# A change to a kernel

A Trainium2 kernel in Tile for eight cores. Each change is traced through the code before it is run; then its result is given, and at the end why.

## The inputs

From the reference program:

~~~python
D_MODEL = 1024
BATCH = 1
SEQ = 1024
DEPTH = 2
D_MIX = D_MODEL
CONV_WIDTH = D_MIX // 4
CONV_GROUPS = 4
CONV_K = 31
MLA_HEADS = 8
MLA_NOPE = 64
MLA_ROPE = 32
MLA_QK = MLA_NOPE + MLA_ROPE
MLA_V = 64
MLA_WIDTH = MLA_HEADS * MLA_V
Q_LORA = 768
KV_LORA = 256
ROPE_THETA = 10000.0
Q_BLOCK = 128
SG_WIDTH = D_MIX - CONV_WIDTH - MLA_WIDTH
SG_HEADS = 4
SG_HEAD_DIM = SG_WIDTH // SG_HEADS
SG_CHUNK = 128
IN_SIZES = (CONV_WIDTH, CONV_WIDTH, CONV_WIDTH,
            Q_LORA, KV_LORA, MLA_ROPE, MLA_WIDTH,
            SG_WIDTH, SG_WIDTH, SG_WIDTH)
IN_COLS = 3 * CONV_WIDTH + Q_LORA + KV_LORA + MLA_ROPE + MLA_WIDTH + 3 * SG_WIDTH
EPS = 1e-6
kernel_name = 'hybrid_conv_mla_sgu_parallel_heads'
_drawn_inputs = setup_float32
def setup_float32(seed: int = 0) -> dict:
    key = jax.random.key(0)
    ks = jax.random.split(key, 24)
    f32 = jnp.float32
    def nrm(k, shape, scale):
        return jax.random.normal(k, shape, f32) * scale
    def gain(k, shape):
        return 1.0 + 0.02 * jax.random.normal(k, shape, f32)
    L = DEPTH
    return {
        'x': jax.random.normal(ks[0], (BATCH, SEQ, D_MODEL), f32),
        'norm_g': gain(ks[1], (L, D_MODEL)),
        'w_in': nrm(ks[2], (L, D_MODEL, IN_COLS), D_MODEL ** -0.5),
        'conv_w': nrm(ks[3], (L, CONV_K, CONV_WIDTH), CONV_K ** -0.5),
        'conv_b': nrm(ks[4], (L, CONV_WIDTH), 0.01),
        'conv_ln_g': gain(ks[5], (L, CONV_WIDTH)),
        'conv_ln_b': nrm(ks[6], (L, CONV_WIDTH), 0.01),
        'conv_pw_w': nrm(ks[7], (L, CONV_WIDTH, CONV_WIDTH), CONV_WIDTH ** -0.5),
        'conv_pw_b': nrm(ks[8], (L, CONV_WIDTH), 0.01),
        'q_norm_g': gain(ks[9], (L, Q_LORA)),
        'w_uq': nrm(ks[10], (L, Q_LORA, MLA_HEADS * MLA_QK), Q_LORA ** -0.5),
        'kv_norm_g': gain(ks[11], (L, KV_LORA)),
        'w_ukv': nrm(ks[12], (L, KV_LORA, MLA_HEADS * (MLA_NOPE + MLA_V)), KV_LORA ** -0.5),
        'qk_q_g': gain(ks[13], (L, MLA_QK)),
        'qk_k_g': gain(ks[14], (L, MLA_QK)),
        'sg_ln_g': gain(ks[15], (L, SG_WIDTH)),
        'sg_ln_b': nrm(ks[16], (L, SG_WIDTH), 0.01),
        'sg_w': nrm(ks[17], (L, SG_HEADS, SG_CHUNK, SG_CHUNK), SG_CHUNK ** -0.5),
        'sg_b': 1.0 + nrm(ks[18], (L, SG_HEADS, SG_CHUNK), 0.1),
        'branch_norm_g': gain(ks[19], (L, D_MIX)),
        'w_out': nrm(ks[20], (L, D_MIX, D_MODEL), D_MIX ** -0.5),
    }
def setup_float32(seed=0):
    import zlib
    import numpy as np
    out = dict(_drawn_inputs(seed))
    spreads = {}
    factors = {'conv_b': 5.094,
     'conv_ln_g': 4.318,
     'conv_ln_b': 8.0,
     'conv_pw_b': 5.572,
     'q_norm_g': 4.163,
     'qk_q_g': 4.172,
     'qk_k_g': 4.588,
     'sg_ln_g': 8.0,
     'sg_ln_b': 27.406,
     'branch_norm_g': 2.699}
    for name, (base, spread) in spreads.items():
        noise = np.random.default_rng([zlib.crc32(name.encode()), seed]).standard_normal(out[name].shape)
        drawn = base * np.exp(spread * noise) if base else spread * noise
        out[name] = __import__('jax').numpy.asarray(drawn.astype(out[name].dtype))
    for name, factor in factors.items():
        out[name] = (out[name] * factor).astype(out[name].dtype)
    return out
def setup_inputs():
    return {k: jnp.asarray(v).astype(jnp.bfloat16) for k, v in setup_float32(0).items()}
~~~

## The kernel

This version passes the check below. Parts that the changes do not touch are left out, as marked.

~~~python
import math
import numpy as np
import ml_dtypes
from concourse import mybir
import concourse.bass as bass
from concourse.replica_groups import get_dma_mask_from_physical, logical_to_physical_core_id
from concourse.libnrt import PhysicalAddress
BF = mybir.dt.bfloat16
HF = mybir.dt.float16
F32 = mybir.dt.float32
AF = mybir.ActivationFunctionType
ALU = mybir.AluOpType
AX = mybir.AxisListType
# ... lines 14 to 16 left out
T = 128
# ... lines 18 to 20 left out
def _tables():
# ... lines 22 to 24 left out
    cs = np.concatenate([np.cos(ang), np.sin(ang)], axis=1).astype(np.float32)
    ident = np.eye(128, dtype=np.float32)
    i = np.arange(128)
    mq = np.where(i[None, :] <= i[:, None], 0.0, NEG)
    mk = np.where(i[:, None] <= i[None, :], 0.0, NEG)
    tri = (i[:, None] <= i[None, :]).astype(np.float32)
    cb = np.concatenate([ident, mq, mk, tri], axis=1).astype(ml_dtypes.bfloat16)
    blk = np.zeros((4, 256), np.float32)
# ... lines 33 to 41 stand in the diff
    blk_d = nc.inline_tensor(blk_np, name="const_blk")
    pid_sp = nc.sync.partition_id()
    pid_v = nc.vector.partition_id()
    import contextlib
    with contextlib.ExitStack() as es:
        cp = es.enter_context(tc.sbuf_pool(name="const", bufs=1))
        wp = es.enter_context(tc.sbuf_pool(name="wts", bufs=1))
        ap = es.enter_context(tc.sbuf_pool(name="act", bufs=1))
        sp = es.enter_context(tc.sbuf_pool(name="small", bufs=2))
        pp = es.enter_context(tc.psum_pool(name="ps", bufs=1))
        _n = [0]
        def ps(tag, shape=(128, 512), dt=F32):
            _n[0] += 1
            return pp.tile(list(shape), dt, tag=tag, bufs=1 if tag == "PV" else 2, name=f"{tag}{_n[0]}")
        def fl(lane, shape=(128, 512), dt=F32):
            _n[0] += 1
            return pp.tile(list(shape), dt, tag=f"fl{lane}" if lane < 2 else "tp", bufs=1, name=f"fl{_n[0]}")
        def tp(shape=(128, 1024), dt=HF):
            _n[0] += 1
            return pp.tile(list(shape), dt, tag="tp", bufs=1, name=f"tp{_n[0]}")
        def sm(n=1, dt=F32):
            _n[0] += 1
            return sp.tile([128, n], dt, bufs=1, name=f"sm{_n[0]}")
        x_sb = ap.tile([128, 1024], BF, tag="xbf", name="x_in")
# ... lines 66 to 71 left out
        last, gate = [], [None]
        DATA = mybir.DependencyInfo(mybir.DependencyClass.Sync, mybir.DependencyReason.DATA)
        def wload(out, in_):
# ... lines 75 to 77 left out
            if gate[0] is not None:
                tc.add_manual_dep(d.ins, gate[0].ins.name, DATA, reason="gate")
# ... lines 80 to 90 left out
        def load(l, *names):
            w = W[l]
            for nm in names:
                if nm == "kv":
                    w["kv"] = win(l, "wkv", 1536, 288)
                elif nm.startswith("cq"):
                    w[nm] = win(l, "w" + nm, 768 + 256 * int(nm[2]), 256)
                elif nm == "ukv":
                    w["ukv"] = wp.tile([128, 2, 1024], BF, tag="wukv", name=f"wukv_{l}")
                    wload(w["ukv"][:], ins["w_ukv"][l].rearrange("(k p) n -> p k n", p=128))
                elif nm == "uq":
                    w["uq"] = wp.tile([128, 6, 768], BF, tag="wuq", name=f"wuq_{l}")
                    for s in range(2):
                        wload(w["uq"][:, :, 384 * s:384 * s + 384],
                              ins["w_uq"][l, :, 384 * s:384 * s + 384].rearrange("(k p) n -> p k n", p=128))
                elif nm == "pw":
                    w["pw"] = wp.tile([128, 2, 256], BF, tag="wpw", name=f"wpw_{l}")
                    wload(w["pw"][:], ins["conv_pw_w"][l].rearrange("(k p) n -> p k n", p=128))
                elif nm == "out":
                    w["out"] = wp.tile([128, 8, 1024], BF, tag="wout", name=f"wout_{l}")
                    for k0, k1 in ((0, 2), (6, 8), (2, 4), (4, 6)):
                        wload(w["out"][:, k0:k1], ins["w_out"][l, k0 * 128:k1 * 128].rearrange("(k p) n -> p k n", p=128))
                else:
                    c0, n, sp_ = {"aag": (0, 512, 2), "uv": (2336, 512, 2), "zc": (512, 256, 1), "zs": (2848, 256, 1),
                                  "zm": (1824, 512, 2)}[nm]
                    w[nm] = win(l, "w" + nm, c0, n, sp_)
# ... lines 117 to 135 left out
        for j, nm in enumerate(("qk_q_g", "qk_k_g")):
# ... lines 137 to 144 left out
        for j, nm in enumerate(("sg_ln_g", "sg_ln_b")):
            nc.sync.dma_start(out=sgl[:, j], in_=ins[nm][:, :].unsqueeze(0).to_broadcast([128, 2, 256]))
        cbias = cp.tile([1, 2, 2, 256], BF, name="cbias")
        for j, nm in enumerate(("conv_b", "conv_pw_b")):
            nc.sync.dma_start(out=cbias[:, j], in_=ins[nm][:, :].unsqueeze(0))
        S.preload_act_table_set("natural_log_exp_and_others")
        idh = cp.tile([128, 128], HF, name="idh")
        V.tensor_copy(idh[:], ident)
        eps = cp.tile([128, 1], F32, name="eps")
# ... lines 154 to 162 left out
        qsc = [cp.tile([128, 1], F32, name=f"qsc{l}") for l in range(2)]
        gbc = [cp.tile([128, 16, 128], HF, name=f"gbc{l}") for l in range(2)]
        wT = cp.tile([128, 8, 128], BF, name="wT")
# ... lines 166 to 198 left out
        def prep_w(lane):
            wt = fl(lane, (128, 8, 128), BF)
            for h in range(8):
                PE.transpose(wt[:, h, :], sgw[:, h, :], ident)
            V.tensor_tensor(out=wT[:], in0=wt[:], in1=tri.unsqueeze(1).to_broadcast([128, 8, 128]), op=ALU.mult)
        def diag_tt(l, c, k0, k1, eng):
            sc = glc[:, 62 * l:62 * l + 62].rearrange("p (k c) -> p c k", c=2)[:, c, k0:k1]
            return eng.tensor_tensor(out=diags[l][:, c, k0:k1, :], in0=ident.unsqueeze(1).to_broadcast([128, k1 - k0, 128]),
                              in1=sc.unsqueeze(2).to_broadcast([128, k1 - k0, 128]), op=ALU.mult)
        def rs(in_, n, scale, outs_):
            L = sm(n)
            S.activation(L[:], in_, AF.Ln, bias=eps[:], scale=scale)
            res = []
            for m, b in outs_:
                o = sm(n)
                if b is None:
                    S.activation(o[:], L[:], AF.Exp, scale=m)
                else:
                    S.activation(o[:], L[:], AF.Exp, scale=m, bias=b)
                res.append(o)
            return L, res
# ... lines 220 to 231 stand in the diff
        V.memset(qsrc[96:128], 0.0)
        V.memset(kvsrc[96:128, :, 0:128], 0.0)
        V.memset(kvsrc[96:97, :, 0:128], 1.0)
        def spin(n):
            d = ps("S", (128, 512))
            for _ in range(n):
                PE.matmul(d[:, 0:128], ones[:], ones[:], start=True, stop=True)
        def a2a(dst, src, stream, pat="R p S f -> S p R f", rep=False):
            with tc.collective(replica_groups=GROUPS, shared_outs=[dst], sems=1, stream=stream) as cc:
                (recv,) = cc.sems
                kw = {"repeat": pat} if rep else {"rearrange": pat}
                inc = cc.remote_dma_broadcast_einops(dst, src, remote_sem=recv, **kw)
                cc.wait_inc(recv, inc, acquire=[dst])
                return cc.last_trigger
        ORD = mybir.DependencyInfo(mybir.DependencyClass.NoSync, mybir.DependencyReason.DATA)
        def pool_after(insts, trig):
            for x in insts:
                tc.add_manual_dep(x.ins, trig.ins.name, ORD, reason="pool order")
        pool_jobs = []
        class St:
# ... lines 252 to 308 stand in the diff
                G.memset(hs[:], 0.0)
                G.tensor_copy(out=hs[:, :, 0:30], in_=z.ub[:, :, 128:158])
# ... lines 311 to 316 stand in the diff
                    for c in range(2):
                        for k in range(0, 31, 4):
                            a.append(diag_tt(1, c, k, min(k + 4, 31), G))
                    pool_after(a, z.htrig)
# ... lines 321 to 465 stand in the diff
            for n in range(2):
                for k in range(4 * n, 4 * n + 4):
                    PE.transpose(xt[:, k, :], x_cur[:, k * 128:(k + 1) * 128], ident if l == 0 else idh)
                V.tensor_tensor(out=hT[:, 4 * n:4 * n + 4], in0=xt[:, 4 * n:4 * n + 4],
                                in1=tok_bc(gla[:, 4 * n:4 * n + 4], 4, 128) if l == 0 else gbc[l][:, 4 * n:4 * n + 4],
                                op=ALU.mult)
            L = sm()
            S.activation(L[:], ssx[:], AF.Ln, bias=eps[:], scale=1.0 / 1024)
            S.activation(rstd[:], L[:], AF.Exp, scale=-0.5)
            S.activation(rstd2[:], L[:], AF.Exp, scale=-1.0)
            V.tensor_scalar(out=nhL[:], in0=L[:], scalar1=-0.5, scalar2=None, op0=ALU.mult)
# ... lines 477 to 483 stand in the diff
                    PE.matmul(pk[:, c * 128:(c + 1) * 128], w["kv"][:, k, c * 128:(c + 1) * 128], hT[:, k, :],
                              start=(k == 0), stop=(k == 7))
            for k in range(8):
                PE.matmul(pk[:, 256:288], hT[:, k, :], w["kv"][:, k, 256:288], start=(k == 0), stop=(k == 7))
            ckg = ap.tile([128, 2, 128], HF, tag="ckg", name=f"ckg{l}")
            cks = ap.tile([128, 2, 128], HF, tag="cks", name=f"cks{l}")
            krss, krj = sm(), sm(32)
            kr, krt, krr = sm(32), sm(32), sm(32)
            V.tensor_tensor(out=ckg[:], in0=pk[:, 0:256].rearrange("p (a b)->p a b", a=2),
                            in1=tok_bc(gla[:, 28 + 2 * l:30 + 2 * l], 2, 128), op=ALU.mult)
            S.activation(cks[:].rearrange("p a b -> p (a b)"), pk[:, 0:256], AF.Square, scale=1.0 / 16)
            S.activation(krr[:], pk[:, 256:288], AF.Copy)
            S.activation(krj[:], krr[:], AF.Square, accum_out=krss[:])
            def kr_ev(E):
                V.tensor_tensor(out=krb[:], in0=krss[:], in1=rstd2[:], op=ALU.mult)
                E.tensor_tensor(out=krt[:, 0:16], in0=krr[:, 16:32], in1=rt[l][:, 3, 0:16], op=ALU.mult)
                E.tensor_tensor(out=krt[:, 16:32], in0=krr[:, 0:16], in1=rt[l][:, 3, 16:32], op=ALU.mult)
# ... lines 501 to 504 left out
                pq = ps("T", (128, 3, 128))
# ... lines 506 to 523 left out
            pkn = ps("S", (128, 8, 64))
            pv = ps("S", (128, 8, 64))
            uk = w["ukv"][:].rearrange("p k (h d) -> p k h d", h=8)
            Lkv, lnskv, skv, skv2 = sm(), sm(), sm(), sm()
# ... lines 528 to 540 left out
            def k_b():
                V.tensor_scalar(out=ssk[:], in0=kss[:], scalar1=skv2[:], scalar2=krb[:], op0=ALU.mult, op1=ALU.add)
                _, f_ = rs(ssk[:], 8, 1.0 / 96, [(-0.5, lnskv[:]), (-0.5, nhL[:])])
# ... lines 544 to 549 left out
            def k_t():
                ptk = tp((128, 8, 128))
                for h in range(8):
                    PE.transpose(ptk[0:96, h, :], kf[:, h, :], idh)
                return ptk
            kvd = ap.tile([128, 8, 256], HF, tag="kvd", name=f"kvd{l}")
            G.memset(kvd[:, :, 192:193], 1.0)
            lnsq, Lq, sq2 = sm(), sm(), sm()
            def q_s():
                for k in range(6):
                    PE.matmul(pk[:, 401:402], cqs[:, k, :], ones[:, 0:1], start=(k == 0), stop=(k == 5))
                S.activation(Lq[:], pk[:, 401:402], AF.Ln, bias=eps[:], scale=rstd2[:])
                V.tensor_scalar(out=lnsq[:], in0=Lq[:], scalar1=-0.5, scalar2=nhL[:], op0=ALU.mult, op1=ALU.add)
                S.activation(sq2[:], lnsq[:], AF.Exp, scale=2.0)
# ... lines 564 to 568 left out
            k_s()
            kr_ev(V if l == 0 else G)
            cq_mm(1)
            k_b()
            sq1 = cq_ev(1)
# ... lines 574 to 580 stand in the diff
            qss = sm(8)
            pqs = []
            def hb(t, a, b):
                return t[:, a:b].unsqueeze(1).to_broadcast([128, 4, b - a])
            def q_mm(i):
                pq = ps("T", (128, 4, 96))
                for k in range(6):
                    PE.matmul(pq[:], cqg[:, k, :], w["uq"][:, k, 384 * i:384 * i + 384], start=(k == 0), stop=(k == 5))
                pqs.append(pq)
            def q_sq(i):
                qsq = ap.tile([128, 4, 96], F32, tag="qsq", bufs=2, name=f"qsq{l}{i}")
                S.activation(qsq[:], pqs[i][:], AF.Square, scale=96.0 ** -0.5)
                V.tensor_reduce(out=qss[:, 4 * i:4 * i + 4], in_=qsq[:], axis=AX.X, op=ALU.add)
            def q_n():
                _, (fq,) = rs(qss[:], 8, sq2[:], [(-0.5, lnsq[:])])
                for i in range(2):
                    sl = slice(4 * i, 4 * i + 4)
                    V.tensor_tensor(out=qf[:, sl], in0=pqs[i][:], in1=tok_bc(fq[:, sl], 4, 96), op=ALU.mult)
            def q_r(i, E):
                sl = slice(4 * i, 4 * i + 4)
                E.tensor_tensor(out=t2[:, sl, 0:16], in0=qf[:, sl, 80:96], in1=hb(rtb[l][:, 1, :], 0, 16), op=ALU.mult)
                E.tensor_tensor(out=t2[:, sl, 16:32], in0=qf[:, sl, 64:80], in1=hb(rtb[l][:, 1, :], 16, 32), op=ALU.mult)
                E.tensor_tensor(out=qf[:, sl, 64:96], in0=qf[:, sl, 64:96], in1=hb(rtb[l][:, 0, :], 0, 32), op=ALU.mult)
# ... lines 604 to 677 stand in the diff
                        o = st[:, (j - 4 * t) * 128:(j - 4 * t + 1) * 128]
# ... lines 679 to 716 stand in the diff
            ssm = sm()
            S.activation(junk[:, 512:1024], ym[:], AF.Square, accum_out=ssm[:])
            _, (r_m,) = rs(ssm[:], 1, 1.0 / 512, [(-0.5, None)])
            pym = tp((128, 8, 128))
            for c in range(4):
                PE.transpose(pym[:, c, :], ym[:, c * 128:(c + 1) * 128], idh)
            V.tensor_tensor(out=z.yT[:, 2:6], in0=pym[:, 0:4], in1=gbc[l][:, 10:14], op=ALU.mult)
            xn = ap.tile([128, 1024], HF if l == 0 else BF, tag="xf" if l == 0 else "xbf", name=f"xn{l}")
            for n in range(2):
                po = ps("S")
                for j, k in enumerate(range(2, 6)):
                    PE.matmul(po[:], z.yT[:, k, :], w["out"][:, k, n * 512:(n + 1) * 512], start=(j == 0), stop=(j == 3))
# ... lines 729 to 738 stand in the diff
            prep_a()
            prep_c()
            prep_r(0)
# ... lines 742 to 749 stand in the diff
            for arm in tc.SwitchCoreId([ET.Pool], n=256):
                r = arm.logical % 8
                base = arm.logical - r
                phys = [logical_to_physical_core_id(base + i, arm.node_id_4) for i in range(8)]
                masks = [get_dma_mask_from_physical(p, phys[0]) for p in phys]
                pa = PhysicalAddress.from_phys(phys[0], node_id=arm.node_id_4)
                for n in range(2):
                    cc.remote_dma(xg[n][:, r, :], xo[:, n * 512:(n + 1) * 512], remote_sem=cc.sems[n], pid=pa.pnc,
# ... lines 758 to 762 left out
~~~

## The check

Each version is built for the chip and then run in the instruction-level simulator with its race detector on. The run must end, and the outputs must be finite and agree with the reference within bounds. A version can fail by a data race, a semaphore race, a deadlock, NaN or inf, wrong values, a read of memory that it has not written, or a refusal by the build. The simulator fills memory that was never written with NaN and refuses most reads of bytes that still belong to an earlier tile. Tile gives a tile its slot at its first write; tiles of one tag take their slots in the order in which the code first writes them, while other ready work may be reordered; a deadlock over slots is found when the kernel is built.

## Change 1, to the kernel above

~~~diff
--- before.py
+++ after.py
@@ -33,9 +33,76 @@
     for g in range(4):
         blk[g, g * 64:(g + 1) * 64] = 1.0
     return cs, cb, blk.astype(ml_dtypes.bfloat16)
+class Clock:
+    def __init__(self):
+        self.reset()
+    def reset(self):
+        self.free, self.cur, self.eng = {"P": 0.0, "V": 0.0, "A": 0.0}, 0.0, None
+    def use(self, eng, cost):
+        hop = 0.0 if self.eng in (None, "P") and eng == "P" else (0.1 if eng == self.eng else 0.2)
+        self.cur = max(self.free[eng], self.cur + hop) + cost
+        self.free[eng], self.eng = self.cur, eng
+class Timed:
+    def __init__(self, eng, key, clock):
+        self._e, self._k, self._c = eng, key, clock
+    def __getattr__(self, name):
+        f = getattr(self._e, name)
+        if name in ("dma_start", "preload_act_table_set", "partition_id"):
+            return f
+        def call(*a, **k):
+            r = f(*a, **k)
+            o = k.get("out", a[0] if a else None)
+            if name in ("tensor_reduce", "bn_stats"):
+                o = k.get("in_", a[1] if len(a) > 1 else o)
+            n = 1
+            for d in o.shape[1:]:
+                n *= d
+            self._c.use(self._k, {"P": 0.02 + 0.00045 * n, "V": 0.08 + 0.00104 * n, "A": 0.09 + 0.00083 * n}[self._k])
+            return r
+        return call
+class Plan:
+    def __init__(self, clock):
+        self.c, self.ev, self.jobs = clock, {}, []
+    def start(self, lane, bonus=0.0, first=0.0):
+        j = [list(lane), None, None, None, first, bonus]
+        self.jobs.append(j)
+        self._next(j)
+    def mark(self, name, delay=0.0):
+        self.ev[name] = self.c.cur + delay
+    def _next(self, j):
+        while True:
+            if j[1] is None:
+                if not j[0]:
+                    self.jobs.remove(j)
+                    return
+                j[3], j[1] = j[0].pop(0)
+            try:
+                d = next(j[1])
+                j[2] = (d,) if isinstance(d, str) else d
+                return
+            except StopIteration:
+                self.ev[j[3]] = self.c.cur
+                j[1] = None
+    def run(self, until=None):
+        while self.jobs and (until is None or until not in self.ev):
+            best = None
+            for j in self.jobs:
+                eng, deps = j[2][0], j[2][1:]
+                if any(d not in self.ev for d in deps):
+                    continue
+                rdy = max([j[4]] + [self.ev[d] for d in deps]) + 0.2
+                t = max(self.c.free[eng], rdy)
+                key = t - j[5]
+                if best is None or key < best[0]:
+                    best = (key, j, rdy)
+            _, j, rdy = best
+            self.c.cur, self.c.eng = rdy, None
+            self._next(j)
+            j[4] = self.c.cur
 def kernel(tc, ins, outs):
     nc = tc.nc
-    V, S, G, PE = nc.vector, nc.scalar, nc.gpsimd, nc.tensor
+    plan_clock = Clock()
+    V, S, G, PE = Timed(nc.vector, "V", plan_clock), Timed(nc.scalar, "A", plan_clock), nc.gpsimd, Timed(nc.tensor, "P", plan_clock)
     cs_np, cb_np, blk_np = _tables()
     cs_d = nc.inline_tensor(cs_np, name="rope_cs")
     cb_d = nc.inline_tensor(cb_np, name="const_bf")
@@ -220,12 +287,12 @@
         def sigm(in_, n, scale, lane):
             _n[0] += 1
             e = ap.tile([128, n], F32, tag=f"sg{n}_{lane}", name=f"sg{_n[0]}")
+            yield "A"
             S.activation(e[:], in_, AF.Exp, scale=scale)
-            yield
+            yield "A"
             S.activation(e[:], e[:], AF.Ln, bias=1.0)
-            yield
+            yield "A"
             S.activation(e[:], e[:], AF.Exp, scale=-1.0)
-            yield
             return e
         kvsrc = ap.tile([128, 8, 192], HF, name="kvsrc")
         qsrc = ap.tile([128, 8, 128], HF, name="qsrc")
@@ -252,57 +319,33 @@
             pass
         def tok_bc(ap_, n, m):
             return ap_.unsqueeze(2).to_broadcast([128, n, m])
-        class Lanes:
-            def __init__(self, n=3):
-                self.pending, self.active, self.done, self.pos = [[] for _ in range(n)], [None] * n, set(), 0
-            def add(self, lane, name, gen, start=0):
-                self.pending[lane].append((name, gen, start))
-            def tick(self, n=1, lanes=(0, 1, 2)):
-                for _ in range(n):
-                    for i in lanes:
-                        if self.active[i] is None and self.pending[i] and self.pending[i][0][2] <= self.pos:
-                            name, gen, _s = self.pending[i].pop(0)
-                            self.active[i] = (name, gen(i))
-                        if self.active[i] is not None:
-                            try:
-                                next(self.active[i][1])
-                            except StopIteration:
-                                self.done.add(self.active[i][0])
-                                self.active[i] = None
-            def until(self, *names):
-                while not all(n in self.done for n in names):
-                    yield
-            def finish(self):
-                self.pos = 1000
-                while any(self.pending) or any(a is not None for a in self.active):
-                    self.tick()
-        def layer(l, x_cur, plan):
+        def layer(l, x_cur, lanes):
             w = W[l]
             z = St()
-            bg = Lanes()
-            tick = bg.tick
+            plan = Plan(plan_clock)
             hT = ap.tile([128, 8, 128], HF, tag="hT", name=f"hT{l}")
             junk = ap.tile([128, 1024], BF, tag="junk", name=f"junk{l}")
             z.yT = ap.tile([128, 8, 128], HF, tag="yT", name=f"yT{l}")
             z.xp = ap.tile([128, 1024], F32, tag="xp", name=f"xp{l}")
             rstd, rstd2, nhL, nrstd = sm(), sm(), sm(), sm()
             def proj(p, nm, c0=0, step=2):
-                n = w[nm].shape[2]
                 for k in range(8):
+                    if k % step == 0:
+                        yield ("P", "w:" + nm)
+                    n = w[nm].shape[2]
                     PE.matmul(p[:, c0:c0 + n], hT[:, k, :], w[nm][:, k, :], start=(k == 0), stop=(k == 7))
-                    if k % step == step - 1:
-                        yield
             def f_aag(i):
                 pa = fl(i)
                 yield from proj(pa, "aag")
                 sa = yield from sigm(pa[:, 256:512], 256, nrstd[:], i)
+                yield "V"
                 u = ap.tile([128, 256], HF, tag="u", name=f"u{l}")
                 V.scalar_tensor_tensor(out=u[:], in0=pa[:, 0:256], scalar=rstd[:], in1=sa[:], op0=ALU.mult, op1=ALU.mult)
-                yield
+                yield "P"
                 put = fl(i, (128, 8, 128), HF)
                 for c in range(2):
                     PE.transpose(put[:, c, :], u[:, c * 128:(c + 1) * 128], idh)
-                yield
+                yield "V"
                 z.ub = ap.tile([128, 2, 160], HF, tag="ub", name=f"ub{l}")
                 V.tensor_copy(z.ub[:, :, 30:158], put[:, 0:2, :])
                 hs = ap.tile([128, 2, 32], HF, tag="hs", name=f"hs{l}")
@@ -311,6 +354,7 @@
                 z.hd = ap.tile([128, 9, 64], HF, tag="hd", name=f"hd{l}")
                 G.memset(z.hd[:, 0, :], 0.0)
                 z.htrig = a2a(z.hd[:, 1:9, :], hs[:].rearrange("p a b -> p (a b)"), f"h{l}", pat="R p f -> S p R f", rep=True)
+                plan.mark("halo", 2.8)
                 if l == 0:
                     a = [bc_in(0, 1)]
                     a += [bc_in(1, 1), bc_in(1, 0)] + prep_r(1)
@@ -321,145 +365,157 @@
             def f_uv(i):
                 puv = fl(i)
                 yield from proj(puv, "uv")
+                yield "A"
                 gsq = ap.tile([128, 512], F32, tag="gsq", name=f"gsq{l}")
                 S.activation(gsq[:], puv[:], AF.Square, scale=rstd[:])
-                yield
+                yield "V"
                 V.tensor_scalar(out=gsq[:], in0=gsq[:], scalar1=2 * 0.7978845608 * 0.044715, scalar2=2 * 0.7978845608,
                                 op0=ALU.mult, op1=ALU.add)
+                yield "V"
                 V.scalar_tensor_tensor(out=gsq[:], in0=puv[:], scalar=rstd[:], in1=gsq[:], op0=ALU.mult, op1=ALU.mult)
-                yield
                 sg = yield from sigm(gsq[:], 512, -1.0, i)
+                yield "V"
                 z.gu = ap.tile([128, 512], F32, tag="gu", name=f"gu{l}")
                 V.scalar_tensor_tensor(out=z.gu[:, 256:512], in0=puv[:, 256:512], scalar=rstd[:], in1=sg[:, 256:512],
                                        op0=ALU.mult, op1=ALU.mult)
+                yield "V"
                 bn, mv = sm(6), sm(2)
                 V.bn_stats(bn[:], z.gu[:, 256:512])
+                yield "V"
                 V.bn_aggr(mv[:], bn[:])
-                yield
-                _, (rsg,) = rs(mv[:, 1:2], 1, 1.0, [(-0.5, None)])
+                yield "A"
+                L_ = sm()
+                S.activation(L_[:], mv[:, 1:2], AF.Ln, bias=eps[:])
+                yield "A"
+                rsg = sm()
+                S.activation(rsg[:], L_[:], AF.Exp, scale=-0.5)
+                yield "V"
                 V.scalar_tensor_tensor(out=z.gu[:, 0:256], in0=puv[:, 0:256], scalar=rstd[:], in1=sg[:, 0:256],
                                        op0=ALU.mult, op1=ALU.mult)
-                yield
+                yield "V"
                 z.vn = ap.tile([128, 256], HF, tag="vn", name=f"vn{l}")
                 V.tensor_scalar(out=z.vn[:], in0=z.gu[:, 256:512], scalar1=mv[:, 0:1], scalar2=rsg[:],
                                 op0=ALU.subtract, op1=ALU.mult)
-                yield
+                yield "V"
                 V.tensor_tensor(out=z.vn[:], in0=z.vn[:], in1=sgl[:, 0, l], op=ALU.mult)
+                yield "V"
                 V.tensor_tensor(out=z.vn[:], in0=z.vn[:], in1=sgl[:, 1, l], op=ALU.add)
             def f_zz(i):
                 pz = fl(i)
                 yield from proj(pz, "zc", 0, 4)
                 yield from proj(pz, "zs", 256, 4)
                 sz = yield from sigm(pz[:], 512, nrstd[:], i)
+                yield "V"
                 z.gz = ap.tile([128, 512], HF, tag="gz", name=f"gz{l}")
                 V.scalar_tensor_tensor(out=z.gz[:], in0=pz[:], scalar=rstd[:], in1=sz[:], op0=ALU.mult, op1=ALU.mult)
             def f_zm(i):
                 pzm = fl(i)
                 yield from proj(pzm, "zm")
                 szm = yield from sigm(pzm[:], 512, nrstd[:], i)
+                yield "V"
                 z.gm = ap.tile([128, 512], HF, tag="gm", name=f"gm{l}")
                 V.scalar_tensor_tensor(out=z.gm[:], in0=pzm[:], scalar=rstd[:], in1=szm[:], op0=ALU.mult, op1=ALU.mult)
+            def norm_rows(y, n, j0, tag):
+                yield "A"
+                ss, L_, r_ = sm(), sm(), sm()
+                S.activation(junk[:, j0:j0 + n], y[:], AF.Square, accum_out=ss[:])
+                yield "A"
+                S.activation(L_[:], ss[:], AF.Ln, bias=eps[:], scale=1.0 / n)
+                yield "A"
+                S.activation(r_[:], L_[:], AF.Exp, scale=-0.5)
+                yield "V"
+                yn = ap.tile([128, n], HF, tag=tag, name=f"{tag}{l}")
+                V.tensor_scalar(out=yn[:], in0=y[:], scalar1=r_[:], scalar2=None, op0=ALU.mult)
+                return yn
             def f_mix(i):
-                yield from bg.until("uv", "zz")
+                yield ("V", "uv", "zz")
                 V.tensor_tensor(out=z.gu[:, 0:256], in0=z.gu[:, 0:256], in1=z.gz[:, 256:512], op=ALU.mult)
+                yield ("P", "wT")
                 pmx = fl(i)
                 PE.matmul(pmx[:, 0:256], sgb[:, l, :], blk[:, :], start=True, stop=False)
                 for h in range(4):
                     PE.matmul(pmx[:, h * 64:(h + 1) * 64], wT[:, 4 * l + h, :], z.vn[:, h * 64:(h + 1) * 64], start=False, stop=(h == 3))
-                yield
-                yield
+                yield "V"
                 ys = ap.tile([128, 256], F32, tag="ys", name=f"ys{l}")
                 V.tensor_tensor(out=ys[:], in0=z.gu[:, 0:256], in1=pmx[:, 0:256], op=ALU.mult)
-                yield
-                sss = sm()
-                S.activation(junk[:, 0:256], ys[:], AF.Square, accum_out=sss[:])
-                yield
-                _, (r_s,) = rs(sss[:], 1, 1.0 / 256, [(-0.5, None)])
-                yield
-                ysn = ap.tile([128, 256], HF, tag="ysn", name=f"ysn{l}")
-                V.tensor_scalar(out=ysn[:], in0=ys[:], scalar1=r_s[:], scalar2=None, op0=ALU.mult)
-                yield
+                ysn = yield from norm_rows(ys, 256, 0, "ysn")
+                yield "P"
                 pys = fl(i, (128, 8, 128), HF)
                 for c in range(2):
                     PE.transpose(pys[:, c, :], ysn[:, c * 128:(c + 1) * 128], idh)
-                yield
+                yield "V"
                 V.tensor_tensor(out=z.yT[:, 6:8], in0=pys[:, 0:2], in1=gbc[l][:, 14:16], op=ALU.mult)
             def f_conv(i):
+                yield ("V", "halo")
                 V.tensor_copy(z.ub[:, :, 0:30],
                               z.hd[:, bass.ds(pid_v, 1), :].rearrange("p o (a b) -> p (o a) b", a=2)[:, :, 0:30])
-                yield
                 dg = diags[l]
                 pcv = fl(i)
                 for c in range(2):
                     o = pcv[:, c * 128:(c + 1) * 128]
                     for k in range(31):
+                        if k % 8 == 0:
+                            yield "P"
                         PE.matmul(o, z.ub[:, c, k:k + 128], dg[:, c, k, :], start=(k == 0), stop=False)
-                        if k % 16 == 15:
-                            yield
                     PE.matmul(o, ones[0:1, :], cbias[:, 0, l, c * 128:(c + 1) * 128], start=False, stop=True)
-                    yield
                 bn2, mv2 = sm(6), sm(2)
+                yield "V"
                 V.bn_stats(bn2[:], pcv[:, 0:256])
+                yield "V"
                 V.bn_aggr(mv2[:], bn2[:])
-                yield
-                _, (rcl,) = rs(mv2[:, 1:2], 1, 1.0, [(-0.5, None)])
-                yield
+                yield "A"
+                L_, rcl = sm(), sm()
+                S.activation(L_[:], mv2[:, 1:2], AF.Ln, bias=eps[:])
+                yield "A"
+                S.activation(rcl[:], L_[:], AF.Exp, scale=-0.5)
+                yield "V"
                 cn = ap.tile([128, 256], HF, tag="cn", name=f"cn{l}")
                 V.tensor_scalar(out=cn[:], in0=pcv[:, 0:256], scalar1=mv2[:, 0:1], scalar2=rcl[:],
                                 op0=ALU.subtract, op1=ALU.mult)
-                yield
+                yield "P"
                 pct = fl(i, (128, 8, 128), HF)
                 for c in range(2):
                     PE.transpose(pct[:, c, :], cn[:, c * 128:(c + 1) * 128], idh)
-                yield
+                yield "V"
                 cl = ap.tile([128, 2, 128], F32, tag="cl", name=f"cl{l}")
                 for c in range(2):
                     V.tensor_scalar(out=cl[:, c, :], in0=pct[:, c, :], scalar1=glb[:, 16 + 2 * l + c:17 + 2 * l + c],
                                     scalar2=glb[:, 20 + 2 * l + c:21 + 2 * l + c], op0=ALU.mult, op1=ALU.add)
-                yield
                 clf = cl[:].rearrange("p a b -> p (a b)")
                 scl = yield from sigm(clf, 256, -1.0, i)
+                yield "V"
                 csl = ap.tile([128, 2, 128], HF, tag="csl", name=f"csl{l}")
                 V.tensor_tensor(out=csl[:].rearrange("p a b -> p (a b)"), in0=clf, in1=scl[:], op=ALU.mult)
-                yield
+                yield ("P", "w:pw")
                 ppw = fl(i)
                 for c in range(2):
                     PE.matmul(ppw[:, 0:256], csl[:, c, :], w["pw"][:, c, :], start=(c == 0), stop=False)
                 PE.matmul(ppw[:, 0:256], ones[0:1, :], cbias[:, 1, l, :], start=False, stop=True)
-                yield
-                yield from bg.until("zz")
+                yield ("V", "zz")
                 yc = ap.tile([128, 256], F32, tag="yc", name=f"yc{l}")
                 V.tensor_tensor(out=yc[:], in0=ppw[:, 0:256], in1=z.gz[:, 0:256], op=ALU.mult)
-                yield
-                ssc = sm()
-                S.activation(junk[:, 256:512], yc[:], AF.Square, accum_out=ssc[:])
-                yield
-                _, (r_c,) = rs(ssc[:], 1, 1.0 / 256, [(-0.5, None)])
-                yield
-                ycn = ap.tile([128, 256], HF, tag="ycn", name=f"ycn{l}")
-                V.tensor_scalar(out=ycn[:], in0=yc[:], scalar1=r_c[:], scalar2=None, op0=ALU.mult)
-                yield
+                ycn = yield from norm_rows(yc, 256, 256, "ycn")
+                yield "P"
                 pyc = fl(i, (128, 8, 128), HF)
                 for c in range(2):
                     PE.transpose(pyc[:, c, :], ycn[:, c * 128:(c + 1) * 128], idh)
-                yield
+                yield "V"
                 V.tensor_tensor(out=z.yT[:, 0:2], in0=pyc[:, 0:2], in1=gbc[l][:, 8:10], op=ALU.mult)
             def f_po(i):
-                yield from bg.until("mix", "conv")
                 for n in range(2):
+                    yield ("P", "mix", "conv", "w:out")
                     po = fl(i)
                     for j, k in enumerate((6, 7, 0, 1)):
+                        if j == 2:
+                            yield "P"
                         PE.matmul(po[:], z.yT[:, k, :], w["out"][:, k, n * 512:(n + 1) * 512], start=(j == 0), stop=(j == 3))
-                        if j % 2:
-                            yield
+                    yield "V"
                     V.tensor_tensor(out=z.xp[:, n * 512:(n + 1) * 512], in0=po[:], in1=x_cur[:, n * 512:(n + 1) * 512], op=ALU.add)
-                    yield
             def f_late(i):
+                yield "P"
                 prep_w(i)
-                yield
+                plan.mark("wT")
             gens = dict(aag=f_aag, uv=f_uv, zz=f_zz, zm=f_zm, mix=f_mix, conv=f_conv, po=f_po, late=f_late)
-            for lane, nm, start in plan:
-                bg.add(lane, nm, gens[nm], start)
             xt = tp((128, 8, 128), BF if l == 0 else HF)
             ssx = sm()
             S.activation(junk[:], x_cur[:], AF.Square, accum_out=ssx[:])
@@ -477,7 +533,6 @@
             V.tensor_scalar(out=nrstd[:], in0=rstd[:], scalar1=-1.0, scalar2=None, op0=ALU.mult)
             if l == 0:
                 prep_b()
-            bg.pos = 1
             pk = ps("PV")
             for c in range(2):
                 for k in range(8):
@@ -574,7 +629,6 @@
             sq1()
             k_c()
             S.activation(skv[:], lnskv[:], AF.Exp)
-            bg.pos = 2
             qf = ap.tile([128, 8, 96], HF, tag="qf", name=f"qf{l}")
             t2 = ap.tile([128, 8, 32], HF, tag="t2", name=f"t2{l}")
             qd = ap.tile([128, 8, 128], HF, tag="qd", name=f"qd{l}")
@@ -604,74 +658,95 @@
                 E.tensor_tensor(out=qf[:, sl, 64:96], in0=qf[:, sl, 64:96], in1=t2[:, sl], op=ALU.add)
             def q_t(i):
                 for h in range(4 * i, 4 * i + 4):
-                    PE.transpose(ptq[0:96, h, :], qf[:, h, :], idh)
-            def q_e(i):
-                return V.tensor_scalar(out=qsrc[0:96, 4 * i:4 * i + 4], in0=ptq[0:96, 4 * i:4 * i + 4], scalar1=qsc[l][0:96],
-                                       scalar2=None, op0=ALU.mult)
+                    PE.transpose(z.ptq[0:96, h, :], qf[:, h, :], idh)
             q_mm(0)
             q_sq(0)
             q_mm(1)
             q_s()
             q_sq(1)
             q_n()
-            ptk = k_t()
-            bg.pos = 3
-            S.activation(kvsrc[:, :, 128:192], pv[:], AF.Copy, scale=skv[:])
-            S.activation(kvsrc[0:96, :, 0:128], ptk[0:96], AF.Copy)
-            a2a(kvd[:, :, 0:192], kvsrc[:], f"kv{l}")
-            if l == 0:
-                load(0, "uv")
-            q_r(0, V)
-            q_r(1, V)
-            tick(QT[l][0])
-            ptq = tp((128, 8, 128))
-            q_t(0)
-            q_t(1)
-            gate[0] = V.tensor_scalar(out=qsrc[0:96], in0=ptq[0:96], scalar1=qsc[l][0:96], scalar2=None, op0=ALU.mult)
-            qtrig = a2a(qd[:], qsrc[:], f"q{l}")
-            if l == 0:
-                pool_after([diag_tt(0, 1, k, min(k + 4, 31), G) for k in range(16, 31, 4)], qtrig)
-            if l == 0:
-                load(0, "zc", "zs", "zm", "pw", "out")
-                load(1, "kv", "cq0", "cq1", "cq2")
-            else:
-                load(1, "pw", "out")
-            bg.pos = 4
-            tick(QT[l][2])
+            def arrive(*names):
+                for nm in names:
+                    plan.ev["w:" + nm] = ARR[l][nm]
+            def m_qk():
+                yield "P"
+                ptk = k_t()
+                yield "A"
+                S.activation(kvsrc[:, :, 128:192], pv[:], AF.Copy, scale=skv[:])
+                S.activation(kvsrc[0:96, :, 0:128], ptk[0:96], AF.Copy)
+                a2a(kvd[:, :, 0:192], kvsrc[:], f"kv{l}")
+                plan.mark("kvd", 2.7)
+                if l == 0:
+                    load(0, "uv")
+                    arrive("uv")
+                yield "V"
+                q_r(0, V)
+                q_r(1, V)
+                yield "P"
+                z.ptq = tp((128, 8, 128))
+                q_t(0)
+                q_t(1)
+                yield "V"
+                gate[0] = V.tensor_scalar(out=qsrc[0:96], in0=z.ptq[0:96], scalar1=qsc[l][0:96], scalar2=None, op0=ALU.mult)
+                qtrig = a2a(qd[:], qsrc[:], f"q{l}")
+                plan.mark("qd", 2.3)
+                if l == 0:
+                    pool_after([diag_tt(0, 1, k, min(k + 4, 31), G) for k in range(16, 31, 4)], qtrig)
+                    load(0, "zc", "zs", "zm", "pw", "out")
+                    arrive("zc", "zs", "zm", "pw", "out")
+                    load(1, "kv", "cq0", "cq1", "cq2")
+                else:
+                    load(1, "out")
+                    arrive("out")
             osrc = ap.tile([128, 8, 64], HF, tag="osrc", name=f"osrc{l}")
             order = list(range(7, -1, -1))
-            mbs, pts, po_t = {}, {}, {}
-            def a_S(i):
-                nk = (i + 1) * 128
-                nt = (nk + 511) // 512
-                mb = sm(1, HF)
-                mx = sm(2)
-                for t in range(nt):
+            mbs, pts, po_t, stl = {}, {}, {}, {}
+            tiles = [(i, t) for i in order for t in range((i + 4) // 4)]
+            def m_S():
+                for n, (i, t) in enumerate(tiles):
+                    yield ("P", "kvd", "qd") + ((f"x{n - 2}",) if n >= 2 else ())
+                    nk = (i + 1) * 128
                     wd = min(512, nk - 512 * t)
                     st = ps("S")
-                    dg = (t == nt - 1)
+                    dg = (t == i // 4)
                     PE.matmul(st[:, 0:wd].rearrange("p (a b) -> p a b", b=128), qd[0:96, i, :],
                               kvd[0:96, 4 * t:4 * t + wd // 128, 0:128], start=True, stop=not dg)
                     if dg:
                         PE.matmul(st[:, wd - 128:wd], ident, mq, start=False, stop=True)
-                    if nt == 1:
-                        V.tensor_reduce(out=mb[:], in_=st[:, 0:wd], axis=AX.X, op=ALU.max, negate=True)
+                    stl[n] = st[:, 0:wd]
+                    plan.mark(f"s{n}")
+            def m_X():
+                mx = None
+                for n, (i, t) in enumerate(tiles):
+                    yield ("V", f"s{n}")
+                    if t == 0:
+                        mb, mx = sm(1, HF), sm(2)
+                        mbs[i] = mb
+                    if i < 4:
+                        V.tensor_reduce(out=mb[:], in_=stl[n], axis=AX.X, op=ALU.max, negate=True)
+                        plan.mark(f"x{n}")
                     else:
-                        V.tensor_reduce(out=mx[:, t:t + 1], in_=st[:, 0:wd], axis=AX.X, op=ALU.max)
-                if nt == 2:
-                    V.tensor_scalar(out=mb[:], in0=mx[:, 0:1], scalar1=mx[:, 1:2], scalar2=-1.0, op0=ALU.max, op1=ALU.mult)
-                mbs[i] = mb
-            def a_M(g):
-                ii = [i for i in order if i // 4 == g]
+                        V.tensor_reduce(out=mx[:, t:t + 1], in_=stl[n], axis=AX.X, op=ALU.max)
+                        plan.mark(f"x{n}")
+                        if t == 1:
+                            V.tensor_scalar(out=mb[:], in0=mx[:, 0:1], scalar1=mx[:, 1:2], scalar2=-1.0, op0=ALU.max, op1=ALU.mult)
+                    if t == i // 4:
+                        plan.mark(f"b{i}")
+            def m_M(g):
+                yield ("P",) + tuple(f"b{i}" for i in range(4 * g, 4 * g + 4))
                 pm = ps("T" if g else "S")
-                for i in ii:
+                for i in range(4 * g, 4 * g + 4):
                     o = (i % 4) * 128
                     PE.matmul(pm[96:97, o:o + 128], mbs[i][:], idh[:], start=True, stop=True)
+                yield "A"
                 S.activation(qd[96:97, 4 * g:4 * g + 4, :], pm[96:97, :].rearrange("p (a b) -> p a b", b=128), AF.Copy)
-            def a_T(i):
-                pT = ap.tile([128, 8, 128], HF, tag="pT", bufs=3, name=f"pT{l}{i}")
-                pts[i] = pT
-                for t in range((i + 4) // 4):
+                plan.mark(f"M{g}")
+            ptl = {}
+            def m_T():
+                for n, (i, t) in enumerate(tiles):
+                    yield ("P", f"M{i // 4}") + ((f"e{n - 2}",) if n >= 2 else ()) + ((f"V{i + 3}",) if i + 3 < 8 else ())
+                    if t == 0:
+                        pts[i] = ap.tile([128, 8, 128], HF, tag="pT", bufs=3, name=f"pT{l}{i}")
                     nb = min(4, i + 1 - 4 * t)
                     st = ps("T")
                     for j in range(4 * t, 4 * t + nb):
@@ -679,38 +754,47 @@
                         PE.matmul(o, kvd[0:97, j, 0:128], qd[0:97, i, :], start=True, stop=(j != i))
                         if j == i:
                             PE.matmul(o, ident, mk, start=False, stop=True)
-                    S.activation(pT[:, 4 * t:4 * t + nb, :], st[:, 0:nb * 128].rearrange("p (a b) -> p a b", b=128), AF.Exp)
-            def a_V(i):
-                g = i // 4
-                if g not in po_t:
-                    po_t[g] = ps("PV" if g else "S")
-                po = po_t[g][:, 0:260].rearrange("p (a b) -> p a b", a=4)
-                for j in range(i + 1):
-                    PE.matmul(po[:, i % 4, :], pts[i][:, j, :], kvd[:, j, 128:193], start=(j == 0), stop=(j == i))
-                if i % 4 == 0:
-                    ri = sm(4)
-                    V.reciprocal(ri[:], po[:, :, 64])
-                    gate[0] = V.tensor_tensor(out=osrc[:, 4 * g:4 * g + 4, :], in0=po[:, :, 0:64], in1=tok_bc(ri[:], 4, 64),
-                                              op=ALU.mult)
-            steps = []
-            for i in order:
-                steps.append((a_S, i))
-                if i == 3:
-                    steps.append((a_M, 1))
-            steps += [(a_T, 7), (a_M, 0), (a_T, 6)]
-            for i in range(7, -1, -1):
-                steps.append((a_V, i))
-                if i >= 2:
-                    steps.append((a_T, i - 2))
-            for s, (f, i) in enumerate(steps):
-                bg.pos = 5 + s
-                f(i)
-                tick(NT[l][0] if f is a_S else NT[l][1])
+                    ptl[n] = (st, nb)
+                    plan.mark(f"t{n}")
+            def m_E():
+                for n, (i, t) in enumerate(tiles):
+                    yield ("A", f"t{n}")
+                    st, nb = ptl[n]
+                    S.activation(pts[i][:, 4 * t:4 * t + nb, :], st[:, 0:nb * 128].rearrange("p (a b) -> p a b", b=128), AF.Exp)
+                    plan.mark(f"e{n}")
+            def m_V():
+                for i in order:
+                    g = i // 4
+                    yield ("P", f"e{max(n for n, (a, _) in enumerate(tiles) if a == i)}")
+                    if g not in po_t:
+                        po_t[g] = ps("PV" if g else "S")
+                    po = po_t[g][:, 0:260].rearrange("p (a b) -> p a b", a=4)
+                    for j in range(i + 1):
+                        PE.matmul(po[:, i % 4, :], pts[i][:, j, :], kvd[:, j, 128:193], start=(j == 0), stop=(j == i))
+                    plan.mark(f"V{i}")
+                    if i % 4 == 0:
+                        yield "V"
+                        ri = sm(4)
+                        V.reciprocal(ri[:], po[:, :, 64])
+                        gate[0] = V.tensor_tensor(out=osrc[:, 4 * g:4 * g + 4, :], in0=po[:, :, 0:64],
+                                                  in1=tok_bc(ri[:], 4, 64), op=ALU.mult)
             od = ap.tile([128, 8, 64], HF, tag="od", name=f"od{l}")
+            plan_clock.reset()
+            plan_clock.free["V"] = 1.5
+            arrive(*(("aag",) if l == 0 else ("aag", "pw", "uv", "zc", "zs", "zm")))
+            if l == 1:
+                plan.ev["wT"] = 0.0
+            gens = dict(aag=f_aag, uv=f_uv, zz=f_zz, zm=f_zm, mix=f_mix, conv=f_conv, po=f_po, late=f_late)
+            for nm, g_ in (("qk", m_qk()), ("V", m_V()), ("T", m_T()), ("E", m_E()), ("M1", m_M(1)), ("M0", m_M(0)),
+                           ("S", m_S()), ("X", m_X())):
+                plan.start([("j" + nm, g_)], bonus=0.4)
+            for i, names in enumerate(lanes):
+                plan.start([(nm, gens[nm](i)) for nm in names], bonus=0.2 if i == 0 else 0.0, first=5.0 if i == 2 else 0.0)
+            plan.run(until="jV")
             a2a(od[:], osrc[:], f"o{l}")
             if l == 0:
-                load(1, "ukv", "uq", "aag", "uv", "zc", "zs", "zm")
-            bg.finish()
+                load(1, "ukv", "uq", "aag", "pw", "uv", "zc", "zs", "zm")
+            plan.run()
             spin(20)
             ym = ap.tile([128, 512], HF, tag="ym", name=f"ym{l}")
             V.tensor_tensor(out=ym[:], in0=od[:].rearrange("p a b -> p (a b)"), in1=z.gm[:], op=ALU.mult)
@@ -729,10 +813,9 @@
                 V.scalar_tensor_tensor(out=xn[:, n * 512:(n + 1) * 512], in0=po[:], scalar=r_m[:],
                                        in1=z.xp[:, n * 512:(n + 1) * 512], op0=ALU.mult, op1=ALU.add)
             return xn
-        PL0 = [(0, "aag", 3), (0, "conv", 11), (0, "po", 40), (1, "uv", 5), (1, "late", 5), (1, "mix", 5), (2, "zz", 6), (2, "zm", 6)]
-        PL1 = [(0, "aag", 3), (0, "conv", 8), (0, "po", 40), (1, "uv", 4), (1, "mix", 4), (2, "zz", 5), (2, "zm", 5)]
-        NT = [(2, 2), (2, 2)]
-        QT = [(4, 1, 4), (5, 1, 4)]
+        LANES = [[["aag", "conv", "po"], ["late", "uv", "mix"], ["zz", "zm"]], [["aag", "conv", "po"], ["uv", "mix"], ["zz", "zm"]]]
+        ARR = [dict(aag=0.0, uv=3.0, zc=6.5, zs=8.0, zm=11.0, pw=12.0, out=18.0),
+               dict(aag=0.0, uv=0.0, zc=0.0, zs=0.0, zm=0.0, pw=0.0, out=12.0)]
         ET = mybir.EngineType
         with tc.manual_schedule(engines={ET.PE, ET.DVE, ET.Activation, ET.SP}):
             spin(60)
@@ -742,8 +825,8 @@
             for c in range(2):
                 for k in range(0, 16 if c else 31, 4):
                     diag_tt(0, c, k, min(k + 4, 31), G)
-            x1 = layer(0, x_sb, PL0)
-            xo = layer(1, x1, PL1)
+            x1 = layer(0, x_sb, LANES[0])
+            xo = layer(1, x1, LANES[1])
         xg = [wp.tile([128, 8, 512], BF, tag=f"diag{n}", name=f"xg{n}") for n in range(2)]
         out_v = outs[0][0].rearrange("(r p) f -> p r f", p=128)
         with tc.collective(replica_groups=GROUPS, shared_outs=[g[:] for g in xg], sems=2, stream="fin") as cc:
~~~

### Trace

1. Hunks in order.
 - `Clock`, `Timed`, `Plan`: build-time Python. `Timed` forwards calls on V, S and PE; `Plan` chooses the emission order.
 - `sigm`: yields now name an engine and come before each op.
 - `Lanes` removed; `f_*` yield engine and event names. Tags fl0, fl1, tp, sg*, gu, ub, hd stay.
 - `norm_rows` replaces inline code; it uses junk columns 0:256 and 256:512, tags ysn and ycn.
 - `bg.pos` lines dropped.
 - `m_qk`, `m_S`, `m_X`, `m_M`, `m_T`, `m_E`, `m_V` replace `a_*` and touch ptk/ptq (tag tp), tags S, T, PV, pT, and qd, kvd, osrc.
 - The layer-1 `pw` load moves to the end of layer 0; `LANES` and `ARR` replace `PL0`, `PL1`, `NT`, `QT`.

2. Wrapper. `Timed.call` takes the shape from `out`, or from `a[0]`, and for `tensor_reduce`/`bn_stats` from the input. Printed calls fit: `V.bn_stats(bn[:], ...)` has `a[1]`, and `V.tensor_reduce(out=..., in_=...)` has `in_`. DMA starts pass through. G stays raw, so `diag_tt(..., G)` is untouched.

3. Can `Plan.run` meet `best` as None? Waited names: `w:*`, `halo`, `uv`, `zz`, `mix`, `conv`, `wT`, `kvd`, `qd`, `s/x/b/M/t/e/V`. Layer 0 arrives aag at the start, the others in `m_qk`. Layer 1 arrives aag, pw, uv, zc, zs, zm, and out in `m_qk`. `wT` is marked by `f_late`, or set to 0.0. `halo` is marked in `f_aag`, which precedes conv in lane 0. There is no cyclic wait among the names: S needs x of n-2, X needs s of n, M needs b, T needs M and e of n-2, V needs e. `self.jobs.remove(j)` finds the right list, since every live job has a generator in slot 1.

4. PSUM banks: S 2, T 2, PV 1, fl0, fl1 and tp 1 each make 8. PE, DVE and ACT follow the emission order, so a slot's old tile must have its last use emitted without depending on PE work behind the new write.

5. Tag S. pkn and pv come first; pv is read by `S.activation(kvsrc[:, :, 128:192], pv[:], ...)` before `qd` is marked, so st0 and st1 follow. `tiles` has 12 entries: two each for i=7..4, one each for 3..0. Trip 0 and 1 need no x; trip 2 waits x0; trip 11 waits x9. M0 waits b0..b3, that is x8..x11, so its pm takes the slot of st10. po_t[0] first writes in V3, after e8, after M0's read. Closed.

6. Tag T. pqs are read in `q_n` before the plan. M1's pm is followed by T tiles only after `plan.mark(f"M{g}")`, which follows the ACT copy. T2 waits e0, T11 waits e9. pT has 3 buffers: i=4 waits V7, i=0 waits V3. V7 waits e1 only, so no loop. PV: pk is done before V7. Closed.

7. Values. S at i=7,t=1 has `nk=1024`, `wd=512`, `dg` true (7//4=1); at i=4,t=1 `wd=128`; at i=3 `wd=512`, t=0. T has nb 4, 1 and 4 there. M writes row 96 of `qd` before T reads rows 0:97, and T waits M. Column 192 of kvd is memset before. Arithmetic equals the removed code.

8. Tag tp is shared by ptk, ptq and lane 2 (`fl(2)`). Suspicion: can pz be first written between ptk and ptq? Then `q_t` on PE would wait for pz's release, which needs later PE chunks: a deadlock. In layer 0 `w:zc` exists only after the gate op is emitted, so it cannot happen. In layer 1 `w:zc` is 0.0 and only `first=5.0` holds lane 2.

9. Layer 1 in numbers. `k_t`: start 0.2, eight transposes at 0.0776, end 0.82. ACT: 1.02+0.2+0.515, then 0.1+0.94, end 2.776. V rotary, rdy 2.976, key 2.576: eight ops of 0.147 or 0.213 with hops 0.2 then 0.1, end 5.314. No other V step is ready earlier, since aag and uv first need projection and ACT. So `q_t` has rdy 5.514 and key max(freeP, 5.514)-0.4; zz has key max(freeP, 5.2). For freeP below 5.2 that is 5.114 against 5.2; above, q_t is still smaller. q_t precedes pz, by a narrow 0.086.

10. Next, could pz be emitted before the gate op that reads ptq? q_t ends near 6.135, so gate key is about 5.935 against zz at least 6.135. A uv V op (key about 5.942 in one tie order) comes after it; the aag op (key about 5.53) ends near 6.28. Even if one such V op slipped ahead, it depends on PE chunks already emitted, so V reaches the gate. No cycle.

11. fl0 and fl1. Each lane is sequential, and each tile's reader is emitted before the next write: pa by u, put by ub, pcv by cn, pct by cl, ppw by yc, pyc by yT, po by xp; wt by wT, puv by gu, pmx by ys, pys by yT. Likewise sg tags: sg512_1's last read is the `z.gu[:, 0:256]` op, before uv ends.

12. Reads before writes. `diags[0]` for c=1, k≥16 is emitted in `m_qk` at about 6; conv waits halo, which is aag's end (over 6) plus 2.8. `bc_in(0, 1)` sits in `f_aag`; its gbc columns are read at the end of mix and conv, both later: mix waits zz, whose zs weights have event 8.0. `w[nm].shape` is now read after the yield, when the weight exists. `z.ptq` is set before `q_t`.

13. Layer-1 `pw` load: tag wpw has one slot, so the DMA waits for layer 0's ppw matmuls, perhaps emitted later. Those depend on csl and the earlier pw load, not on the layer-1 load. The queue used by `wload` lies in left-out lines. On SP this only delays other layer-1 weights.

14. Collectives: every core emits the same order, and each a2a has its own stream name; halo data reaches `z.ub` through the tracked tile `z.hd`. The event delays are only planning numbers; real waits remain Tile's.

15. Weighing: no fault was followed to failure. The riskiest access is lane 2's pz in bank tp beside ptq in layer 1, closed by `first=5.0 if i == 2` together with `bonus=0.4`. The forecast is a pass, with a slot deadlock as the main residual risk.

Verdict before the run: it passes the check (chance of passing: 77 in 100).

### Result

The version passed the check.

## Why change 1 passed

A near version read memory that it had not written, or went out of bounds:

~~~text
concourse.bass_interp.WorkerFailure: Worker process crashed during simulation: 1 (exit code 1), 2 (exit code 1), 3 (exit code 1), 4 (exit code 1), 5 (exit code 1), 6 (exit code 1), 7 (exit code 1), 8 (exit code 1)
Worker 1 raised RuntimeError: Attempt to read data for sbuf tensor sm63_695 (id: 112) accessed memory that's uninitialized
(The other workers' errors are in this exception's `raised`, and on stderr.)
~~~

From that version to this one:

~~~diff
--- before.py
+++ after.py
@@ -731,5 +731,6 @@
                         if t == 1:
                             V.tensor_scalar(out=mb[:], in0=mx[:, 0:1], scalar1=mx[:, 1:2], scalar2=-1.0, op0=ALU.max, op1=ALU.mult)
-                    plan.mark(f"b{i}")
+                    if t == i // 4:
+                        plan.mark(f"b{i}")
             def m_M(g):
                 yield ("P",) + tuple(f"b{i}" for i in range(4 * g, 4 * g + 4))
~~~

The `plan.mark` names decide only the order in which the code emits instructions. Tile then tracks dependences in that order. So a reader emitted ahead of its writer reads a tile that nothing has filled.

The tightest place is `b4`. For i of 4 to 7 the tile `mb` is written only at t = 1, by the `V.tensor_scalar(out=mb[:], ...)`; trip t = 0 fills one column of `mx`. `m_M(1)` waits for `b4` to `b7` and feeds `mbs[i][:]` to a matmul.

In the near version `plan.mark(f"b{i}")` runs after every trip, so `b4` exists after tile n = 6, while `mbs[4]` is written at n = 7. Both `M1` and `X` can then be ready at the same time with bonus 0.4. `if best is None or key < best[0]` keeps the earlier job on a tie, and `M1` is started before `X`, so the matmul could be emitted first. The message names `sm63_695`, an `sm` tile, as an uninitialized SBUF read; only `m_M` waits for the `b` marks, and the only `sm` tile it reads is `mbs[i]`.

This version guards the mark with `if t == i // 4`: for i = 4 that is t = 1, after the `tensor_scalar`; for i below 4 it is t = 0, after the negated reduce.

On a chip. No chip run of this version is shown, and a pass in the simulator leaves that open.

The trace in hindsight. Step 3 comes nearest to the deciding place with "M needs b", and step 5 lists the tiles, but neither asks whether `b{i}` is marked only after `mb` is written; the real risk was left unclosed. The trace put its weight on tag tp in steps 8 to 10. There the margin recounts as 5.2 − 5.114 = 0.086, and the pass agrees that no build-time slot cycle arises. Step 10's "about 5.942" and "about 5.53" are stated without a derivation. Step 13 leaned on the left-out body of `wload`; the pass shows that the moved `pw` load causes no failure in the checked run.

To carry over. When a change lets a build-time planner choose emission order from event names, check for each mark that the last write of the data it announces has been emitted, especially where a loop fills that data over two trips.
